# Conditioned convolution and gating mixer, then a top-4 mixture of 32 experts

A Trainium2 kernel in Tile, and a series of changes to it. Each change is traced through the code, then its result is given.

The kernel normalizes 256 tokens of width 1024, modulates them by a conditioning vector, runs a convolution and gating mixer, and forms the residual `x1` and the router input `h2`. The router turns expert counts into a list of jobs of at most 128 tokens; 31 jobs run in a static Python loop and up to eight more in `tc.If` blocks. For each job, one-hot matmuls gather tokens into `S`, streamed weight chunks give the gate, up and down products, and a weighted one-hot `ohT` scatters the job's output `ob` into `y`. Small work units queued in `waiting` and `active` are interleaved with the large matmuls by `tick` and `begin`, while DVE is under `tc.manual_schedule`. Tile supplies the semaphores and the slots of each tag, and a last normalization of `y` uses the statistics that `bn_stats` left in `bstf`.

## The inputs

The reference program's inputs, by name, type and shape:

~~~text
x: float32 [1, 256, 1024]
c: float32 [1, 1024]
w_mod: float32 [1, 1024, 6144]
b_mod: float32 [1, 6144]
w_in: float32 [1, 1024, 6144]
b_in: float32 [1, 6144]
conv_w: float32 [1, 31, 1024]
conv_b: float32 [1, 1024]
ln_a_g: float32 [1, 1024]
ln_a_b: float32 [1, 1024]
w_a: float32 [1, 1024, 1024]
b_a: float32 [1, 1024]
ln_v_g: float32 [1, 1024]
ln_v_b: float32 [1, 1024]
w_s: float32 [1, 8, 128, 128]
b_s: float32 [1, 8, 128]
w_b: float32 [1, 1024, 1024]
b_b: float32 [1, 1024]
w_out: float32 [1, 1024, 1024]
b_out: float32 [1, 1024]
post1_g: float32 [1, 1024]
post1_b: float32 [1, 1024]
w_router: float32 [1, 1024, 32]
b_router: float32 [1, 32]
w_gu: float32 [1, 32, 1024, 2048]
b_gu: float32 [1, 32, 2048]
w_dn: float32 [1, 32, 1024, 1024]
b_dn: float32 [1, 32, 1024]
post2_g: float32 [1, 1024]
post2_b: float32 [1, 1024]
~~~

## The kernel

This version passes the check below. Parts that the changes do not touch are left out, as marked.

~~~python
from contextlib import ExitStack
import concourse.bass as bass
import concourse.tile as tile
from concourse import mybir
from concourse.bass import ds
from concourse.masks import make_identity
from concourse._compat import with_exitstack
F32 = mybir.dt.float32
F32R = mybir.dt.float32r
I32 = mybir.dt.int32
U32 = mybir.dt.uint32
AF = mybir.ActivationFunctionType
ALU = mybir.AluOpType
ET = mybir.EngineType
PSUM = bass.MemoryType.PSUM
P = 128
T = 256
NT = 2
D = 1024
KC = 8
E = 32
TOPK = 4
TAPS = 31
PADL = TAPS - 1
NJOB = 40
NSTATIC = 31
NMAX = 39
GATED = (NSTATIC - 3) // 2 * 2 - 1
TAIL_JOBS = ((31, 32), (33, 34), (35, 36), (37, 38))
LN_EPS = 1e-5
ALPHA = float(2.0 ** 0.25)
SW_A = 1.702
OFF = 1000.0
C_CONVB, C_LNAG, C_LNAB, C_BA, C_BB, C_LNVG, C_LNVB, C_BIN = 31, 32, 33, 34, 35, 36, 37, 38
NPAR = 44
NAT_V = (0, 2, 3)
NAT_U = (0, 2, 3)
NAT_G = (0, 2, 3)
NAT_B = ()
NAT_A = ()
NAT_O = ()
NAT_E = ()
AHEAD = 2
MOD_DVE = (1, 3)
NSPL = 2
N_RAW, N_HI, N_LO = 4, 9, 5
MANUAL = {ET.DVE}
@with_exitstack
def kernel_body(ctx, tc, a, out):
    nc = tc.nc
    pe, ve, sc, gp, sp = nc.tensor, nc.vector, nc.scalar, nc.gpsimd, nc.sync
    const = ctx.enter_context(tc.tile_pool(name="const", bufs=1))
    rawp = ctx.enter_context(tc.tile_pool(name="rawp", bufs=N_RAW))
    hip = ctx.enter_context(tc.tile_pool(name="hip", bufs=N_HI))
    lop = ctx.enter_context(tc.tile_pool(name="lop", bufs=N_LO))
    a8 = ctx.enter_context(tc.tile_pool(name="a8", bufs=8))
    yap = ctx.enter_context(tc.tile_pool(name="yap", bufs=1))
    sm = ctx.enter_context(tc.tile_pool(name="sm", bufs=2))
    big = ctx.enter_context(tc.tile_pool(name="big", bufs=3, space=PSUM))
    msp = ctx.enter_context(tc.tile_pool(name="msp", bufs=2, space=PSUM))
    mix = ctx.enter_context(ExitStack())
    rows = mix.enter_context(tc.tile_pool(name="rows", bufs=5))
    tmp = mix.enter_context(tc.tile_pool(name="tmpm", bufs=2))
    uid = [0]
    def nm(s):
        uid[0] += 1
        return f"{s}_{uid[0]}"
    def A8(shape, dt=F32, name="a8"):
        return a8.tile(shape, dt, name=nm(name), tag="a8")
    def BIG():
        return big.tile([P, D], F32, name=nm("big"), tag="big")
    def MS():
        return msp.tile([P, 512], F32, name=nm("ms"), tag="ms")
    def ROW(name, n=P):
        return rows.tile([n, D], F32, name=nm(name), tag="row")
    def f(t):
        return t.bitcast(F32)
    def split(src, hi, lo):
        sc.copy(hi, src)
        ve.tensor_tensor(lo, src, f(hi), op=ALU.subtract)
    def raw_tile():
        return rawp.tile([P, 2 * D], F32, name=nm("raw"), tag="raw")
    def bc_ap(ap, n):
        return bass.AP(tensor=ap.tensor, offset=ap.offset, ap=[[0, P], [1, n]])
    def bcast_pair(n0, n1, eng):
        t = A8([P, 2, D], name="pair")
        for i, n in enumerate((n0, n1)):
            eng.dma_start(t[:, i], bc_ap(a[n], D))
        return t
    class Chunk:
        def __init__(self, load, native):
            self.load, self.native = load, native
            self.raw = self.hi = self.lo = None
    chunks = []
    issued = [0]
    def chunk(i):
        while issued[0] <= min(i + AHEAD, len(chunks) - 1):
# ... lines 98 to 100 left out
            if not c.native:
                c.hi, c.lo = [], []
                for q in range(NSPL):
                    n = 2 * D // NSPL
                    hi = hip.tile([P, n], F32R, name=nm("hi"), tag="hi")
                    lo = lop.tile([P, n], F32R, name=nm("lo"), tag="lo")
                    split(c.raw[:, q * n:(q + 1) * n], hi, lo)
                    for o in range(0, n, D):
                        c.hi.append(hi[:, o:o + D])
                        c.lo.append(lo[:, o:o + D])
        return chunks[i]
    def load_rows2(w, c0, ci):
        raw = raw_tile()
        sp.dma_start(raw.rearrange("p (k c) -> p k c", k=2),
                     w[ci * 256:(ci + 1) * 256, c0:c0 + D].rearrange("(k p) c -> p k c", p=P))
        return raw
    seq = {}
    def push_block(key, w, c0, native):
        seq[key] = len(chunks)
        for ci in range(4):
            chunks.append(Chunk(lambda ci=ci: load_rows2(w, c0, ci), ci in native))
    for b, nat in ((1, ()), (0, ()), (3, NAT_V), (2, NAT_U), (5, NAT_G), (4, NAT_G)):
        push_block(("in", b), a["w_in"][0], b * D, nat)
    push_block("b", a["w_b"][0], 0, NAT_B)
    push_block("a", a["w_a"][0], 0, NAT_A)
    push_block("out", a["w_out"][0], 0, NAT_O)
    st = [dict(gated=j >= GATED) for j in range(NMAX)]
    def expert_reg(j):
        if "e" not in st[j]:
            st[j]["e"] = sp.value_load(ints[0:1, j:j + 1], min_val=0, max_val=E - 1)
        return st[j]["e"]
    def load_gu(j, k):
        raw = raw_tile()
        if j == 0:
            src = a["w_gu"][0, 0, k * P:(k + 1) * P]
        else:
            src = a["w_gu"][0, ds(expert_reg(j), 1), k * P:(k + 1) * P].rearrange("o p c -> p (o c)")
        sp.dma_start(raw, src)
        return raw
    def load_dn(j, ci):
        raw = raw_tile()
        if j == 0:
            src = a["w_dn"][0, 0, ci * 256:(ci + 1) * 256].rearrange("(k p) c -> p k c", p=P)
        else:
            src = a["w_dn"][0, ds(expert_reg(j), 1), ci * 256:(ci + 1) * 256].rearrange("o (k p) c -> p (o k) c", p=P)
        sp.dma_start(raw.rearrange("p (k c) -> p k c", k=2), src)
        return raw
    def push_gu(j):
        seq["gu", j] = len(chunks)
        for k in range(KC):
            chunks.append(Chunk(lambda k=k: load_gu(j, k), k in NAT_E))
    def push_dn(j):
        seq["dn", j] = len(chunks)
        for ci in range(4):
            chunks.append(Chunk(lambda ci=ci: load_dn(j, ci), False))
    for j in range(NSTATIC):
        push_gu(j)
        if j:
            push_dn(j - 1)
    push_dn(NSTATIC - 1)
    crow = tmp.tile([KC, P], F32, name="crow", tag="m2")
    sp.dma_start(crow, a["c"][0].rearrange("(k p) -> k p", p=P))
    ident = const.tile([P, P], F32, name="ident")
    make_identity(nc, ident)
    ones = const.tile([P, P], F32, name="ones")
    gp.memset(ones, 1.0)
    csil = tmp.tile([KC, P], F32, name="csil", tag="m2")
    sc.activation(csil, crow, AF.Silu)
    condT = const.tile([P, KC], F32, name="condT")
    pc = MS()
    pe.transpose(pc[:, :KC], csil, ident[:KC, :KC])
    ve.tensor_copy(condT, pc[:, :KC])
    def mod_chunk(part, k):
        raw = raw_tile()
        sp.dma_start(raw, a["w_mod"][0, k * P:(k + 1) * P, part * 2048:(part + 1) * 2048])
        return raw
    def mod_acc(part):
        acc = A8([P, 2048], name="macc")
        gp.memset(acc, 0.0)
        gp.dma_start(acc[0:1], a["b_mod"][0:1, part * 2048:(part + 1) * 2048])
        return acc
    def mod_add(acc, raw, k):
        ve.scalar_tensor_tensor(acc, raw, condT[:, k:k + 1], acc, op0=ALU.mult, op1=ALU.add)
# ... lines 184 to 193 left out
    onesD = const.tile([P, P], F32, name="onesD")
    gp.memset(onesD, 1.0 / D)
    jp = tmp.tile([P, P], F32, name="jp", tag="m2")
    gp.iota(jp, pattern=[[1, P]], base=0, channel_multiplier=-1, allow_small_or_imprecise_dtypes=True)
    iota_s = const.tile([P, P], F32, name="iota_s")
    gp.iota(iota_s, pattern=[[1, P]], base=1, channel_multiplier=0, allow_small_or_imprecise_dtypes=True)
    pio = const.tile([P, 1], F32, name="pio")
    gp.iota(pio, pattern=[[0, 1]], base=0, channel_multiplier=1, allow_small_or_imprecise_dtypes=True)
    eps = const.tile([P, 1], F32, name="eps")
    gp.memset(eps, LN_EPS)
    rep = const.tile([E, P], F32, name="rep")
    gp.iota(rep.rearrange("p (q e) -> p q e", q=4), pattern=[[0, 4], [1, E]], base=0, channel_multiplier=-1,
            allow_small_or_imprecise_dtypes=True)
    gp.tensor_scalar(rep, rep, 0.0, None, op0=ALU.is_equal)
    hmask = const.tile([P, 2], F32, name="hmask")
# ... lines 209 to 211 left out
    triu = const.tile([P, P], F32, name="triu")
    gp.tensor_scalar(triu, jp, 0.0, None, op0=ALU.is_ge)
    strict = const.tile([E, E], F32, name="strict")
    gp.tensor_scalar(strict, jp[:E, :E], 0.0, None, op0=ALU.is_gt)
    dshift = const.tile([P, P], F32, name="dshift")
    gp.tensor_tensor(dshift, jp, jp, op=ALU.mult)
    gp.tensor_scalar(dshift, dshift, 4096.0, None, op0=ALU.is_equal)
    pio1 = const.tile([P, 1], F32, name="pio1")
    gp.tensor_scalar(pio1, pio, OFF + 1.0, None, op0=ALU.add)
    hi64 = const.tile([P, 1], F32, name="hi64")
    gp.tensor_scalar(hi64, pio, 64.0, -64.0, op0=ALU.is_ge, op1=ALU.mult)
    e0 = const.tile([E, 1], F32, name="e0")
    gp.tensor_scalar(e0, pio[:E], 0.0, None, op0=ALU.is_equal)
    iota_j = const.tile([E, NJOB], F32, name="iota_j")
    gp.tensor_scalar(iota_j, iota_s[:E, :NJOB], -1.0, None, op0=ALU.add)
    def ln_stats(src):
        bst = sm.tile([P, 2, 6], F32, name=nm("bst"), tag="bst")
        for i in range(2):
            ve.bn_stats(bst[:, i], src[:, i * 512:(i + 1) * 512])
        mv = sm.tile([P, 2], F32, name=nm("mv"), tag="mv")
        ve.bn_aggr(mv, bst)
        rs = sm.tile([P, 1], F32, name=nm("rs"), tag="rs")
        sc.activation(rs, mv[:, 1:2], AF.Sqrt, bias=eps, scale=1.0)
        ve.reciprocal(rs, rs)
        return mv[:, 0:1], rs
    def ln_plain(dst, src):
        mu, rs = ln_stats(src)
        ve.tensor_scalar(dst, src, mu, rs, op0=ALU.subtract, op1=ALU.mult)
    def ln_affine(dst, src, g, b):
        mu, rs = ln_stats(src)
        ve.scalar_tensor_tensor(dst, src, mu, g, op0=ALU.subtract, op1=ALU.mult)
        ve.scalar_tensor_tensor(dst, dst, rs, b, op0=ALU.mult, op1=ALU.add)
    def ln_sum(dst, p_, q_, g, b, junk):
        s1 = sm.tile([P, 1], F32, name=nm("s1"), tag="s1")
        ve.scalar_tensor_tensor(dst, p_, 1.0, q_, op0=ALU.mult, op1=ALU.add, accum_out=s1)
        ve.tensor_scalar(s1, s1, -1.0 / D, None, op0=ALU.mult)
        s2 = sm.tile([P, 1], F32, name=nm("s2"), tag="s2")
        sc.activation(junk, dst, AF.Square, bias=s1, scale=1.0, accum_out=s2)
        rs = sm.tile([P, 1], F32, name=nm("rs"), tag="rs")
        sc.activation(rs, s2, AF.Sqrt, bias=eps, scale=1.0 / D)
        ve.reciprocal(rs, rs)
        ve.scalar_tensor_tensor(dst, dst, s1, g, op0=ALU.add, op1=ALU.mult)
        ve.scalar_tensor_tensor(dst, dst, rs, b, op0=ALU.mult, op1=ALU.add)
    ps0, ps1 = BIG(), BIG()
    outs = [t_[:, n * 512:(n + 1) * 512] for t_ in (ps0, ps1) for n in range(2)]
    for k in range(KC):
        if k:
            raws.append(mod_chunk(0, k))
        if k == 2:
            for t in range(NT):
                ln_plain(xs[:, t], xs[:, t])
        if k in MOD_DVE:
            mod_add(acc, raws[k], k)
            continue
        if k == KC - 1:
            for n in range(4):
                pe.matmul(outs[n], lhsT=ones, rhs=acc[:, n * 512:(n + 1) * 512], start=False, stop=False)
        for n in (2, 3, 0, 1):
            pe.matmul(outs[n], lhsT=condT[:, k:k + 1].to_broadcast([P, P]), rhs=raws[k][:, n * 512:(n + 1) * 512],
                      start=k == 0, stop=k == KC - 1)
    for t in range(NT):
        ve.scalar_tensor_tensor(xs[:, t], ps1, 1.0, xs[:, t], op0=ALU.add, op1=ALU.mult)
        ve.tensor_tensor(xs[:, t], xs[:, t], ps0, op=ALU.add)
    hT = A8([P, KC, T], name="hT")
    hT_hi = A8([P, KC, T], F32R, "hThi")
    hT_lo = A8([P, KC, T], F32R, "hTlo")
    for kk in range(KC // 2):
        ps = MS()
        for i in range(2):
            k = kk * 2 + i
            for t in range(NT):
                pe.transpose(ps[:, i * T + t * P:i * T + (t + 1) * P], xs[:, t, k * P:(k + 1) * P], ident)
        k2s = slice(kk * 2, kk * 2 + 2)
        sc.copy(hT[:, k2s].rearrange("p k t -> p (k t)"), ps)
        split(hT[:, k2s], hT_hi[:, k2s], hT_lo[:, k2s])
    par = const.tile([P, KC, NPAR], F32, name="par")
    pt = MS()
    for k in range(KC):
        pe.transpose(pt[:, k * NPAR:(k + 1) * NPAR], prow[:, k * P:(k + 1) * P], ident[:NPAR, :NPAR])
    sc.copy(par, pt[:, :KC * NPAR].rearrange("p (k c) -> p k c", k=KC))
    def bcol(n, c):
        return par[:, n, c:c + 1]
    bgq = []
    def bg_step(budget):
        while bgq and budget > 0:
            cost, fn = bgq.pop(0)
            fn()
            budget -= cost
# ... lines 300 to 318 left out
    def z_block(b):
        return gemm_T(seq["in", b], hT, hT_hi, hT_lo)
    g1, sh2, sc2 = ROW("g1"), ROW("sh2"), ROW("sc2")
    g2c = const.tile([P, D], F32, name="g2c")
    modst = {}
    def mod1_add(k):
        if k == 0:
            modst["a1"] = mod_acc(1)
        mod_add(modst["a1"], mod_chunk(1, k), k)
    def mod1_fin():
        for h, r in enumerate((g1, sh2)):
            for n in range(2):
                ps = MS()
                c = h * D + n * 512
                pe.matmul(ps, lhsT=ones, rhs=modst["a1"][:, c:c + 512], start=True, stop=True)
                sc.copy(r[:, n * 512:(n + 1) * 512], ps)
    def mod_row_half(q, ci):
        raw = raw_tile()
        sp.dma_start(raw.rearrange("p (k c) -> p k c", k=2),
                     a["w_mod"][0, ci * 256:(ci + 1) * 256, q * D:(q + 1) * D].rearrange("(k p) c -> p k c", p=P))
        return raw
    def mod_sc2_add(ci):
        if ci == 0:
            modst["a2"] = ROW("sacc")
            gp.memset(modst["a2"], 0.0)
            gp.dma_start(modst["a2"][0:1], a["b_mod"][0:1, 4 * D:5 * D])
        raw = mod_row_half(4, ci)
        for k2 in range(2):
            mod_add(modst["a2"], raw[:, k2 * D:(k2 + 1) * D], 2 * ci + k2)
    def mod_sc2_fin():
        for n in range(2):
            ps = MS()
            pe.matmul(ps, lhsT=ones, rhs=modst["a2"][:, n * 512:(n + 1) * 512], start=True, stop=True)
            sc.activation(sc2[:, n * 512:(n + 1) * 512], ps, AF.Identity, bias=ones[:, 0:1], scale=1.0)
    def mod_g2(ci):
        if ci == 0:
            modst["g2"] = BIG()
            modst["b2"] = ROW("bg2", 1)
            gp.dma_start(modst["b2"], a["b_mod"][0:1, 5 * D:6 * D])
        pg = modst["g2"]
        raw = mod_row_half(5, ci)
        for k2 in range(2):
            k = 2 * ci + k2
            for n in range(2):
                pe.matmul(pg[:, n * 512:(n + 1) * 512], lhsT=condT[:, k:k + 1].to_broadcast([P, P]),
                          rhs=raw[:, k2 * D + n * 512:k2 * D + (n + 1) * 512], start=k == 0, stop=False)
        if ci == 3:
            for n in range(2):
                pe.matmul(pg[:, n * 512:(n + 1) * 512], lhsT=ones[0:1, :], rhs=modst["b2"][:, n * 512:(n + 1) * 512],
                          start=False, stop=True)
            sc.copy(g2c, pg)
# ... lines 370 to 376 left out
    ya = yap.tile([P, KC, PADL + T], F32, name="ya", tag="ya")
# ... lines 378 to 381 left out
    def conv(n, t0, t1):
        for t in range(t0, t1):
            if t == 0:
                ve.tensor_scalar(cT[:, n], ya[:, n, 0:T], bcol(n, 0), bcol(n, C_CONVB), op0=ALU.mult, op1=ALU.add)
            else:
                ve.scalar_tensor_tensor(cT[:, n], ya[:, n, t:t + T], bcol(n, t), cT[:, n], op0=ALU.mult, op1=ALU.add)
# ... lines 388 to 393 left out
    wsT = rows.tile([P, KC, P], F32, name="wsT", tag="row")
# ... lines 395 to 428 left out
    for gg in range(KC // 2):
        ps = MS()
        m2 = tmp.tile([P, 512], F32, name=nm("m2"), tag="m2")
# ... lines 432 to 456 left out
    rstd = tmp.tile([P, T], F32, name="rstd", tag="m2")
    def lna_mean():
        pm = MS()
        for n in range(KC):
            pe.matmul(pm[:, :T], lhsT=onesD, rhs=cT[:, n], start=n == 0, stop=n == KC - 1)
        for h in range(2):
            hs = slice(h * 4, h * 4 + 4)
            ve.tensor_tensor(cT[:, hs], cT[:, hs], pm[:, None, :T].to_broadcast([P, 4, T]), op=ALU.subtract)
            sc.activation(sq[:, hs], cT[:, hs], AF.Square)
    def lna_var():
        pv = MS()
        for n in range(KC):
            pe.matmul(pv[:, :T], lhsT=onesD, rhs=sq[:, n], start=n == 0, stop=n == KC - 1)
        sc.activation(rstd, pv[:, :T], AF.Sqrt, bias=eps, scale=1.0)
        ve.reciprocal(rstd, rstd)
    def lna_out(h):
        hs = slice(h * 4, h * 4 + 4)
        ve.tensor_tensor(cT[:, hs], cT[:, hs], rstd[:, None, :].to_broadcast([P, 4, T]), op=ALU.mult)
        for n in range(h * 4, h * 4 + 4):
            sc.activation(cT[:, n], cT[:, n], AF.Silu, bias=bcol(n, C_LNAB), scale=bcol(n, C_LNAG))
        split(cT[:, hs], ca_hi[:, hs], ca_lo[:, hs])
    bgq += [(9.0, lna_mean), (9.0, lna_var), (9.0, lambda: lna_out(0)), (9.0, lambda: lna_out(1))]
    z = gemm_T(seq["b"], uT, sb_hi, sb_lo)
    bg_step(100.0)
    bgq += [(2.3, lambda ci=ci: mod_sc2_add(ci)) for ci in range(4)] + [(0.0, mod_sc2_fin)]
    for n in range(KC):
        ve.scalar_tensor_tensor(sgb[:, n], z[n], bcol(n, C_BB), sgb[:, n], op0=ALU.add, op1=ALU.mult)
# ... lines 484 to 486 left out
    for n in range(KC):
        ve.scalar_tensor_tensor(sga[:, n], z[n], bcol(n, C_BA), sga[:, n], op0=ALU.add, op1=ALU.mult)
        if n % 2:
            n2 = slice(n - 1, n + 1)
            ve.tensor_tensor(sga[:, n2], sga[:, n2], sgb[:, n2], op=ALU.add)
            split(sga[:, n2], m_hi[:, n2], m_lo[:, n2])
    yo = [BIG(), BIG()]
    for ci in range(4):
# ... lines 495 to 512 left out
    gp.dma_start(bo, bc_ap(a["b_out"], D))
    p1 = bcast_pair("post1_g", "post1_b", gp)
    x1 = A8([P, NT, D], name="x1")
    gp.dma_start(x1, a["x"][0].rearrange("(t p) d -> p t d", p=P))
    ve.tensor_tensor(bo, bo, g1, op=ALU.mult)
    for t in range(NT):
        ve.scalar_tensor_tensor(x1[:, t], x1[:, t], ALPHA, bo, op0=ALU.mult, op1=ALU.add)
    h2 = A8([P, NT, D], name="h2")
    h2_hi = A8([P, NT, D], F32R, "h2hi")
    h2_lo = A8([P, NT, D], F32R, "h2lo")
    for t in range(NT):
        ve.tensor_tensor(h2[:, t], yo[t], g1, op=ALU.mult)
        ln_sum(x1[:, t], h2[:, t], x1[:, t], p1[:, 0], p1[:, 1], h2[:, t])
        mu, rs = ln_stats(x1[:, t])
        ve.scalar_tensor_tensor(h2[:, t], x1[:, t], mu, sc2, op0=ALU.subtract, op1=ALU.mult)
        ve.scalar_tensor_tensor(h2[:, t], h2[:, t], rs, sh2, op0=ALU.mult, op1=ALU.add)
        sc.copy(h2_hi[:, t], h2[:, t])
    mod_g2(0)
    wr = rows.tile([P, KC, P], F32, name="wr", tag="row")
    gp.memset(wr, 0.0)
    gp.dma_start(wr[:, :, 0:E], a["w_router"][0].rearrange("(k p) e -> p k e", p=P))
    br = const.tile([P, E], F32, name="br")
    gp.dma_start(br, bc_ap(a["b_router"], E))
    h2T = A8([P, KC, T], name="h2T")
    for kk in range(KC // 2):
        ps = MS()
        for i in range(2):
            k = kk * 2 + i
            for t in range(NT):
                pe.transpose(ps[:, i * T + t * P:i * T + (t + 1) * P], h2[:, t, k * P:(k + 1) * P], ident)
        sc.copy(h2T[:, kk * 2:kk * 2 + 2].rearrange("p k t -> p (k t)"), ps)
    pl = MS()
    for t in range(NT):
        for k in range(KC):
# ... lines 547 to 549 left out
    mask = const.tile([P, NT, E], F32, name="mask")
    comb = const.tile([P, NT, E], F32, name="comb")
    for t in range(NT):
        lg = sm.tile([P, E], F32, name=nm("lg"), tag="lg")
        ve.tensor_tensor(lg, pl[:, t * P:t * P + E], br, op=ALU.add)
        v8 = sm.tile([P, 8], F32, name=nm("v8"), tag="v8")
        ve.max(v8, lg)
        i8 = sm.tile([P, 8], U32, name=nm("i8"), tag="i8")
        ve.max_index(i8, v8, lg)
        i8f = sm.tile([P, 8], F32, name=nm("i8f"), tag="i8f")
# ... lines 560 to 563 left out
        ng = sm.tile([P, 1], F32, name=nm("ng"), tag="ng")
        ve.tensor_scalar(ng, v8[:, 0:1], -1.0, None, op0=ALU.mult)
        ex = sm.tile([P, E], F32, name=nm("ex"), tag="ex")
        sc.activation(ex, lg, AF.Exp, bias=ng, scale=1.0)
        su = sm.tile([P, 1], F32, name=nm("su"), tag="su")
        ve.scalar_tensor_tensor(ex, ex, 1.0, mask[:, t], op0=ALU.mult, op1=ALU.mult, accum_out=su)
        ve.reciprocal(su, su)
        ve.tensor_scalar(comb[:, t], ex, su, None, op0=ALU.mult)
    pcn = MS()
    for t in range(NT):
        pe.matmul(pcn[:E, 0:P], lhsT=mask[:, t], rhs=ones, start=t == 0, stop=t == NT - 1)
    cnt = const.tile([E, 1], F32, name="cnt")
    ve.tensor_copy(cnt, pcn[:E, 0:1])
    nj = const.tile([E, 1], F32, name="nj")
    ve.tensor_scalar(nj, cnt, 0.0, e0, op0=ALU.is_gt, op1=ALU.max)
    ve.scalar_tensor_tensor(nj, cnt, float(P), nj, op0=ALU.is_gt, op1=ALU.add)
    pst = MS()
    pe.matmul(pst[:E, 0:P], lhsT=strict, rhs=nj.to_broadcast([E, P]), start=True, stop=True)
    start = const.tile([E, 1], F32, name="start")
    ve.tensor_copy(start, pst[:E, 0:1])
    pr = MS()
    pe.matmul(pr[:, 0:E], lhsT=triu, rhs=mask[:, 0], start=True, stop=True)
    pe.matmul(pr[:, E:2 * E], lhsT=triu, rhs=mask[:, 1], start=True, stop=False)
    pe.matmul(pr[:, E:2 * E], lhsT=ones, rhs=mask[:, 0], start=False, stop=True)
    pos = const.tile([P, NT, E], F32, name="pos")
    ve.scalar_tensor_tensor(pos, pr[:, 0:2 * E].rearrange("p (t e) -> p t e", t=NT), OFF, mask, op0=ALU.add, op1=ALU.mult)
    endj = const.tile([E, 1], F32, name="endj")
    ve.tensor_tensor(endj, start, nj, op=ALU.add)
    J = const.tile([E, P], F32, name="J")
    gp.memset(J, 0.0)
    JR = const.tile([E, NJOB], F32R, name="JR")
    ge = sm.tile([E, NJOB], F32, name="ge", tag="ge")
    ve.tensor_scalar(ge, iota_j, start, None, op0=ALU.is_ge)
    ve.scalar_tensor_tensor(J[:, :NJOB], iota_j, endj, ge, op0=ALU.is_lt, op1=ALU.mult)
    rhs = const.tile([E, P], F32, name="jrhs")
    gp.memset(rhs, 0.0)
    bas = sm.tile([E, NJOB], F32, name="bas", tag="ge")
    ve.tensor_scalar(bas, iota_j, start, float(P), op0=ALU.subtract, op1=ALU.mult)
    ve.tensor_tensor(rhs[:, 0:NJOB], bas, J[:, :NJOB], op=ALU.mult)
    ncn = sm.tile([E, NJOB], F32, name="ncn", tag="ge")
    ve.tensor_scalar(ncn, bas, cnt, -1.0, op0=ALU.subtract, op1=ALU.mult)
    ve.tensor_tensor(rhs[:, NJOB:2 * NJOB], ncn, J[:, :NJOB], op=ALU.mult)
    ve.tensor_scalar(rhs[:, 2 * NJOB:3 * NJOB], J[:, :NJOB], pio[:E], None, op0=ALU.mult)
    ve.tensor_copy(rhs[:, 3 * NJOB:3 * NJOB + 1], nj)
    pb = MS()
    pe.matmul(pb[:, 0:P], lhsT=ones[:E, :], rhs=rhs, start=True, stop=True)
    bc = const.tile([P, P], F32, name="bc")
    ve.tensor_copy(bc, pb[:, 0:P])
    base_b = bc[:, 0:NJOB]
    fA = const.tile([P, NJOB], F32, name="fA")
    ve.tensor_scalar(fA, bc[:, NJOB:2 * NJOB], 64.0, None, op0=ALU.is_gt)
    posT = const.tile([E, T], F32R, name="posT")
    combT = const.tile([E, T], F32, name="combT")
    pp = MS()
    for t in range(NT):
        pe.transpose(pp[:E, t * P:(t + 1) * P], pos[:, t], ident)
        pe.transpose(pp[:E, T + t * P:T + (t + 1) * P], comb[:, t], ident)
    ve.tensor_copy(posT, pp[:E, 0:T])
    pj = MS()
    for t in range(NT):
        pe.matmul(pj[:, t * P:(t + 1) * P], lhsT=f(posT)[:, t * P:(t + 1) * P], rhs=J, start=True, stop=True)
    P1 = const.tile([P, NT, NJOB], F32, name="P1")
    PL = const.tile([P, NT, NJOB], F32, name="PL")
    offl = sm.tile([P, NJOB], F32, name="offl", tag="off")
    ve.tensor_scalar(offl, fA, 3936.0, 64.0, op0=ALU.mult, op1=ALU.add)
    for t in range(NT):
        ve.scalar_tensor_tensor(P1[:, t], pj[:, t * P:t * P + NJOB], -OFF, base_b, op0=ALU.add, op1=ALU.subtract)
        ve.tensor_tensor(PL[:, t], P1[:, t], offl, op=ALU.add)
    ints = const.tile([1, 2 * NJOB + 1 + NJOB // 2], I32, name="ints")
# ... lines 633 to 635 left out
    fB = const.tile([P, NJOB], F32, name="fB")
    ve.tensor_scalar(fB, bc[:, NJOB:2 * NJOB], 64.0, None, op0=ALU.is_le)
    tgtA = const.tile([P, NJOB], F32, name="tgtA")
    ve.tensor_scalar(tgtA, base_b, pio1, None, op0=ALU.add)
    tgt = const.tile([P, NJOB], F32, name="tgt")
    ve.scalar_tensor_tensor(tgt, fB, hi64, tgtA, op0=ALU.mult, op1=ALU.add)
    ve.tensor_copy(JR, J[:, :NJOB])
    ve.tensor_copy(combT, pp[:E, T:2 * T])
    mod_g2(2)
    mod_g2(3)
    braw = A8([P, D], name="braw")
    for r in range(4):
        gp.dma_start(braw[r * E:(r + 1) * E], a["b_gu"][0, :, (r % 2) * D:(r % 2 + 1) * D])
    ve.tensor_scalar(braw, braw, hmask[:, 1:2], None, op0=ALU.add)
    bgu = const.tile([P, D], F32R, name="bgu")
    ve.tensor_copy(bgu, braw)
    ve.tensor_tensor(bgu[64:P], braw[64:P], f(bgu)[64:P], op=ALU.subtract)
    pq = MS()
    pe.matmul(pq[:, 0:P], lhsT=rep, rhs=J, start=True, stop=True)
    JQ = const.tile([P, NJOB, 2, 2], F32, name="JQ")
    for h in range(2):
        ve.tensor_scalar(JQ[:, :, h, 0], pq[:, 0:NJOB], hmask[:, h:h + 1], None, op0=ALU.mult)
        ve.tensor_tensor(JQ[:, :, h, 1], JQ[:, :, h, 0], fA, op=ALU.mult)
    for t in range(NT):
        ve.tensor_tensor(h2_lo[:, t], h2[:, t], f(h2_hi)[:, t], op=ALU.subtract)
    bdn = A8([E, D], name="bdn")
    gp.dma_start(bdn, a["b_dn"][0])
    y = A8([P, NT, D], name="y")
    mix.close()
    tmp = ctx.enter_context(tc.tile_pool(name="tmp", bufs=2))
    def mm512(outs, lhsT, w, start=False, stop=False):
        for n, o in enumerate(outs):
            pe.matmul(o, lhsT=lhsT, rhs=w[:, n * 512:(n + 1) * 512], start=start, stop=stop)
    def halves(t_):
        return [t_[:, n * 512:(n + 1) * 512] for n in range(2)]
    def gather(p):
        js = [j for j in (2 * p, 2 * p + 1) if j < NMAX]
        oh = tmp.tile([P, NT, 2 * P], F32R, name=nm("oh"), tag="oh", bufs=2)
        ol = tmp.tile([P, NT, 2 * P], F32R, name=nm("ol"), tag="ol", bufs=1)
        S = A8([P, KC, 2, P], F32R, "S")
        for t in range(NT):
# ... lines 677 to 679 left out
        for i, j in enumerate(js):
            sel = tmp.tile([P, 2, 2, 64], F32R, name=nm("sel"), tag="sel", bufs=3)
            gp.tensor_copy(sel, JQ[:, j, :, :, None].to_broadcast([P, 2, 2, 64]))
            st[j].update(S=S, i=i, oh=oh, sel=sel.rearrange("p h a s -> p h (a s)"))
        def unit(kk):
            box = []
            def mm():
                box.append(MS())
                for i in range(2):
                    k = kk * 2 + i
                    for q, (hs, o_) in enumerate(((h2_hi, oh), (h2_lo, ol))):
                        for t in range(NT):
                            pe.matmul(box[0][:, i * T:(i + 1) * T], lhsT=hs[:, t, k * P:(k + 1) * P], rhs=o_[:, t],
                                      start=q == 0 and t == 0, stop=q == 1 and t == NT - 1)
            return [mm, lambda: sc.copy(S[:, kk * 2:kk * 2 + 2].rearrange("p k i s -> p (k i s)"), box[0])]
        return [unit(kk) for kk in range(KC // 2)]
    def gather_lo(p):
        S3 = A8([P, KC, 2, P], F32R, "S3")
        for j in (2 * p, 2 * p + 1):
            if j < NMAX:
                st[j]["S3"] = S3
        oh = st[2 * p]["oh"]
        fl = ints[0:1, 2 * NJOB + 1 + p:2 * NJOB + 2 + p]
        rv = nc.values_load(fl, engines=(ET.PE, ET.Activation), min_val=0, max_val=2)
        with tc.If(rv > 0):
            for kk in range(KC // 2):
                ps = MS()
                for i in range(2):
                    k = kk * 2 + i
                    for t in range(NT):
                        pe.matmul(ps[:, i * T:(i + 1) * T], lhsT=h2_lo[:, t, k * P:(k + 1) * P], rhs=oh[:, t],
                                  start=t == 0, stop=t == NT - 1)
                sc.copy(S3[:, kk * 2:kk * 2 + 2].rearrange("p k i s -> p (k i s)"), ps)
    def slot_weights(j, target):
        box = []
        def mm():
            box.append(MS())
            pe.matmul(box[0][:, 0:T], lhsT=JR[:, j:j + 1].to_broadcast([E, P]), rhs=posT, start=True, stop=True)
            pe.matmul(box[0][:, T:2 * T], lhsT=J[:, j:j + 1].to_broadcast([E, P]), rhs=combT, start=True, stop=True)
        def out_():
            st[j]["ohT"] = ohT = tmp.tile([P, T], F32, name=nm("ohT"), tag="ohT", bufs=3)
            sc.mul(ohT, box[0][:, T:2 * T], 1.0 / SW_A)
            ve.scalar_tensor_tensor(ohT, box[0][:, 0:T], target[:, j:j + 1], ohT, op0=ALU.is_equal, op1=ALU.mult)
        return [mm, out_]
    def gate_up_out(s):
        s["g"] = g = yap.tile([P, 2 * D], F32, name=nm("g"), tag="ya")
        for n in range(2):
            sc.copy(g[:, n * D:(n + 1) * D], s["ps"][n])
    waiting, active = [], []
    def tick():
        for u_ in active:
            u_.pop(0)()
        active[:] = [u_ for u_ in active if u_]
    def begin():
        if waiting and not active:
            u_ = waiting.pop(0)
            u_.pop(0)()
            if u_:
                active.append(u_)
    def flush():
        while waiting or active:
            tick()
            begin()
    def flush_active():
        while active:
            tick()
    def run_gu(j):
        s = st[j]
        s["ps"] = [BIG(), BIG()]
        S, i = s["S"], s["i"]
        outs = [halves(t_) for t_ in s["ps"]]
        todo = []
        for k in range(KC):
            ck = chunk(seq["gu", j] + k)
            tick()
            todo.append((k, ck))
            for h in range(2):
                if ck.native:
                    mm512(outs[h], f(S)[:, k, i], ck.raw[:, h * D:(h + 1) * D], start=k == 0)
                else:
                    mm512(outs[h], S[:, k, i], ck.hi[h], start=k == 0)
            if not ck.native:
                for h in range(2):
                    mm512(outs[h], S[:, k, i], ck.lo[h])
            begin()
            if k % 2 == 0:
                continue
            with tc.If(s["a"] > 0):
                for kk, ck in todo:
                    for h in range(2):
                        if ck.native:
                            mm512(outs[h], f(s["S3"])[:, kk, i], ck.raw[:, h * D:(h + 1) * D])
                        else:
                            mm512(outs[h], s["S3"][:, kk, i], ck.hi[h])
            todo = []
        for h in range(2):
            mm512(outs[h], s["sel"][:, h], bgu, stop=True)
        active.append([lambda: gate_up_out(s)])
    def swiglu_in(pss, x):
        r = slice(x * 64, x * 64 + 64)
        gt = tmp.tile([P, 4, 64], F32, name=nm("gt"), tag="gt", bufs=2)
        ut = tmp.tile([P, 4, 64], F32, name=nm("ut"), tag="ut", bufs=1)
        ve.tensor_scalar(gt, pss[0][:, :, r], 7.0, None, op0=ALU.min)
        sc.activation(gt, gt, AF.Silu, scale=SW_A)
        ve.tensor_scalar(ut, pss[1][:, :, r], 8.0, -6.0, op0=ALU.min, op1=ALU.max)
        return gt, ut
    def swiglu_out(dst, gu):
        dst = gu[0] if dst is None else dst
        ve.tensor_tensor(dst, gu[1], gu[0], op=ALU.mult)
        return dst
    def to_channels(g, rhs_, hh):
        pss = []
        for part in range(2):
            ps = MS()
            for i in range(4):
                c = part * KC + hh * 4 + i
                pe.matmul(ps[:, i * P:(i + 1) * P], lhsT=g[:, c * P:(c + 1) * P], rhs=rhs_, start=True, stop=True)
            pss.append(ps.rearrange("p (c s) -> p c s", c=4))
        return pss
    def fold_units(j):
        s = st[j]
        def unit(hh):
            c4 = slice(hh * 4, hh * 4 + 4)
            box = []
            def mm():
                if hh == 0:
                    s["Sd"] = A8([P, 2, KC, P], F32R, "Sd")
                    s["fold"] = fold = tmp.tile([P, P], F32, name=nm("fold"), tag="fold")
                    gp.tensor_scalar(fold, dshift, fB[:, j:j + 1], None, op0=ALU.mult)
                    gp.tensor_tensor(fold, fold, ident, op=ALU.add)
                box.append(to_channels(s["g"], s["fold"], hh))
            def act1():
                box.append(swiglu_in(box[0], 0))
            def act2():
                Sd = s["Sd"]
                act = swiglu_out(None, box[1])
                sc.copy(Sd[:, 0, c4, 0:64], act)
                ve.tensor_tensor(Sd[:, 0, c4, 64:P], act, f(Sd)[:, 0, c4, 0:64], op=ALU.subtract)
                with tc.If(s["av"] > 0):
                    act = swiglu_out(None, swiglu_in(box[0], 1))
                    sc.copy(Sd[:, 1, c4, 0:64], f(Sd)[:, 0, c4, 64:P])
                    sc.copy(Sd[:, 0, c4, 64:P], act)
                    ve.tensor_tensor(Sd[:, 1, c4, 64:P], act, f(Sd)[:, 0, c4, 64:P], op=ALU.subtract)
            return [mm, act1, act2]
        return [unit(hh) for hh in range(2)]
    def run_dn(j):
        s = st[j]
        pd = BIG()
        outs = halves(pd)
        Sd = s["Sd"]
        todo = []
        for ci in range(4):
            ck = chunk(seq["dn", j] + ci)
            tick()
            for h in range(2):
                k = 2 * ci + h
                todo.append((k, ck.hi[h]))
                mm512(outs, Sd[:, 0, k], ck.hi[h], start=k == 0)
                if k < KC - 1:
                    mm512(outs, Sd[:, 0, k], ck.lo[h])
            begin()
            if ci % 2 == 0:
                continue
            with tc.If(s["a"] > 0):
                for k, hi in todo:
                    mm512(outs, Sd[:, 1, k], hi)
            todo = []
        mm512(outs, Sd[:, 0, KC - 1], ck.lo[1], stop=True)
        active.append([lambda: dn_out(s, pd)])
    def dn_out(s, pd):
        s["ob"] = tmp.tile([P, D], F32, name=nm("ob"), tag="ob", bufs=2)
        if s["gated"]:
            ve.tensor_tensor(s["ob"], pd, g2c, op=ALU.mult)
        else:
            sc.copy(s["ob"], pd)
    bstf = const.tile([P, NT, 2, 6], F32, name="bstf")
    def scatter_units(js):
        fin = js[0] >= NSTATIC - 1
        def unit(t, n):
            yy = y[:, t, n * 512:(n + 1) * 512]
            box = []
            def add():
                ve.tensor_tensor(yy, yy, box[0], op=ALU.add)
                if fin:
                    ve.bn_stats(bstf[:, t, n], yy)
            def mm():
                box.append(MS())
                for i, j in enumerate(js):
                    pe.matmul(box[0], lhsT=st[j]["ohT"][:, t * P:(t + 1) * P], rhs=st[j]["ob"][:, n * 512:(n + 1) * 512],
                              start=i == 0, stop=i == len(js) - 1)
            return [mm, add]
        return [unit(t, n) for t in range(NT) for n in range(2)]
    def start_units():
        def unit(t, n):
            box = []
            def mm():
                box.append(MS())
                pe.matmul(box[0], lhsT=combT[:, t * P:(t + 1) * P], rhs=bdn[:, n * 512:(n + 1) * 512],
                          start=True, stop=True)
            return [mm, lambda: sc.copy(y[:, t, n * 512:(n + 1) * 512], box[0])]
        return [unit(t, n) for t in range(NT) for n in range(2)]
    def gate_units():
        def unit(t):
            ve.tensor_tensor(y[:, t], y[:, t], g2c, op=ALU.mult)
            ve.scalar_tensor_tensor(y[:, t], x1[:, t], ALPHA, y[:, t], op0=ALU.mult, op1=ALU.add)
        return [[lambda t=t: unit(t)] for t in range(NT)]
    def flags(j):
        fl = ints[0:1, NJOB + 1 + j:NJOB + 2 + j]
        st[j]["a"] = pe.value_load(fl, min_val=0, max_val=1)
        st[j]["av"] = nc.values_load(fl, engines=(ET.DVE, ET.Activation), min_val=0, max_val=1)
    with tc.manual_schedule(engines=MANUAL):
        waiting += gather(0)
        flush()
        gather_lo(0)
        unsc = []
        last = NSTATIC - 1
        for j in range(NSTATIC):
            flags(j)
            waiting += fold_units(j - 1) if j else start_units()
            if j % 2 == 1 and j + 1 < NSTATIC:
                waiting += gather((j + 1) // 2)
            if j % 2 == 0 and j:
                waiting += scatter_units(unsc)
                unsc = []
                if j == GATED + 1:
                    waiting += gate_units()
            if j:
                waiting.append(slot_weights(j - 1, tgt))
            run_gu(j)
            if j == 0:
                flush()
                continue
            if j % 2 == 1 and j + 1 < NSTATIC:
                flush_active()
                gather_lo((j + 1) // 2)
            if j == last:
                flush()
                waiting += fold_units(last)
            run_dn(j - 1)
            unsc.append(j - 1)
        flush_active()
        p2 = bcast_pair("post2_g", "post2_b", gp)
        waiting += [slot_weights(last, tgt)] + scatter_units(unsc)
        run_dn(last)
        waiting += scatter_units([last])
        flush()
    def tail_job(j):
        s = st[j]
        oh = tmp.tile([P, NT, 2 * P], F32R, name=nm("oh"), tag="oh", bufs=2)
        for t in range(NT):
            for h in range(2):
                gp.tensor_scalar(oh[:, t, h * P:(h + 1) * P], iota_s, P1[:, t, j:j + 1], None, op0=ALU.is_equal)
        S = A8([P, KC, 2 * P], F32, "St")
        for kk in range(KC // 2):
            ps = MS()
            for i in range(2):
                k = kk * 2 + i
                for q, hs in enumerate((h2_hi, h2_lo)):
                    for t in range(NT):
                        pe.matmul(ps[:, i * T:(i + 1) * T], lhsT=hs[:, t, k * P:(k + 1) * P], rhs=oh[:, t],
                                  start=q == 0 and t == 0, stop=q == 1 and t == NT - 1)
            sc.copy(S[:, kk * 2:kk * 2 + 2].rearrange("p k s -> p (k s)"), ps)
        s["ps"] = [BIG(), BIG()]
        outs = [halves(t_) for t_ in s["ps"]]
        for k in range(KC):
            raw = load_gu(j, k)
            for h in range(2):
                mm512(outs[h], S[:, k, 0:P], raw[:, h * D:(h + 1) * D], start=k == 0)
        sel = tmp.tile([P, 2, 2, 64], F32R, name=nm("sel"), tag="sel", bufs=3)
        gp.tensor_copy(sel, JQ[:, j, :, 0:1, None].to_broadcast([P, 2, 2, 64]))
        for h in range(2):
            mm512(outs[h], sel[:, h].rearrange("p a s -> p (a s)"), bgu, stop=True)
        gate_up_out(s)
        aT = A8([P, KC, P], F32, "aT")
        for hh in range(2):
            pss = to_channels(s["g"], ident, hh)
            for x in range(2):
                swiglu_out(aT[:, hh * 4:hh * 4 + 4, x * 64:x * 64 + 64], swiglu_in(pss, x))
        pd = BIG()
        for ci in range(4):
            raw = load_dn(j, ci)
            for k2 in range(2):
                k = ci * 2 + k2
                mm512(halves(pd), aT[:, k], raw[:, k2 * D:(k2 + 1) * D], start=k == 0, stop=k == KC - 1)
        dn_out(s, pd)
        waiting.append(slot_weights(j, tgtA))
        waiting.extend(scatter_units([j]))
        flush()
    njr = nc.values_load(ints[0:1, NJOB:NJOB + 1], min_val=0, max_val=NMAX)
    for js in TAIL_JOBS:
        with tc.If(njr > js[0]):
            for j in js:
                tail_job(j)
    for t in range(NT):
        mv = sm.tile([P, 2], F32, name=nm("mv"), tag="mv")
        ve.bn_aggr(mv, bstf[:, t])
        rs = sm.tile([P, 1], F32, name=nm("rs"), tag="rs")
        sc.activation(rs, mv[:, 1:2], AF.Sqrt, bias=eps, scale=1.0)
        ve.reciprocal(rs, rs)
        ve.scalar_tensor_tensor(y[:, t], y[:, t], mv[:, 0:1], p2[:, 0], op0=ALU.subtract, op1=ALU.mult)
        for n in range(2):
            ns = slice(n * 512, (n + 1) * 512)
            ve.scalar_tensor_tensor(y[:, t, ns], y[:, t, ns], rs, p2[:, 1, ns], op0=ALU.mult, op1=ALU.add)
            sp.dma_start(out[0, t * P:(t + 1) * P, ns], y[:, t, ns])
_INS = ["x", "c", "w_mod", "b_mod", "w_in", "b_in", "conv_w", "conv_b", "ln_a_g", "ln_a_b", "w_a", "b_a",
        "ln_v_g", "ln_v_b", "w_s", "b_s", "w_b", "b_b", "w_out", "b_out", "post1_g", "post1_b",
        "w_router", "b_router", "w_gu", "b_gu", "w_dn", "b_dn", "post2_g", "post2_b"]
def kernel(**inputs):
# ... lines 988 to 993 left out
    for name in _INS:
        v = _np.ascontiguousarray(inputs[name])
        arrays[f"in_{name}_dram"] = v
        args[name] = nc.dram_tensor(f"in_{name}_dram", v.shape, mybir.dt.from_np(v.dtype), kind="ExternalInput").ap()
    o = nc.dram_tensor("out_0_dram", (1, T, D), F32, kind="ExternalOutput").ap()
# ... lines 999 to 1003 left out
~~~

## The check

Each version is built for the chip and then run in the instruction-level simulator with its race detector on. The run must end, and the outputs must be finite and agree with the reference within bounds. A version can fail by a data race (a PSUM bank conflict among them), a semaphore race, a deadlock, NaN or inf, wrong values, a read of memory that it has not written, or a refusal by the build. The simulator fills memory that was never written with NaN and refuses most reads of bytes that still belong to an earlier tile. Tile gives a tile its slot at its first write; tiles of one tag take their slots in the order in which the code first writes them, while other ready work may be reordered; a deadlock over slots is found when the kernel is built.

## Change 1, to the kernel above

~~~diff
--- before.py
+++ after.py
@@ -901,8 +901,6 @@
             if j % 2 == 0 and j:
                 waiting += scatter_units(unsc)
                 unsc = []
-                if j == GATED + 1:
-                    waiting += gate_units()
             if j:
                 waiting.append(slot_weights(j - 1, tgt))
             run_gu(j)
~~~

The change deletes the two lines of the static loop that append `gate_units()` to `waiting` at `j == GATED + 1`, leaving its definition and the `gated` flag in `st` as they were. Two things are to be checked: whether every job's output summed into `y` is still scaled by `g2c` exactly once, and whether `ALPHA` times `x1` is still added to `y` before `bn_stats` reads it.

`GATED` is (31 - 3) // 2 * 2 - 1 = 27. `dn_out` therefore multiplies `pd` by `g2c` for jobs 27 and above and runs `sc.copy(s["ob"], pd)` for jobs 0 to 26. `scatter_units` adds each `ob` into `y`, on top of the `combT` by `bdn` product that `start_units` copied there. At `j == 28` the list `unsc` is [25, 26], so the deleted append stood right behind the last unscaled scatter. Without it the `bdn` term and jobs 0 to 26 carry no `g2c`, jobs 27 to 38 carry one, and `y` sums both kinds.

`ALPHA` times `x1` enters `y` in `unit(t)` of `gate_units`, which is now defined and never called. For `js` = [30], `fin` is 30 >= 30, so `ve.bn_stats(bstf[:, t, n], yy)` reads a `y` that lacks the residual, and the final loop normalizes that sum with those statistics. Every byte of `y` is still written and every wait still met, so the run ends with finite values that are wrong for all tokens.

Verdict: it gives wrong values.

Result: the version gave wrong values.

~~~text
output 0 (1, 256, 1024): relative error 1.402e+00 (under 2e-2 is asked for); farthest at (0, 162, 619): -0.5220034122467041 for 9.610334396362305
~~~

## Change 2, to the kernel above

~~~diff
--- before.py
+++ after.py
@@ -260,7 +260,7 @@
         if k == 2:
             for t in range(NT):
                 ln_plain(xs[:, t], xs[:, t])
-        if k in MOD_DVE:
+        if k in (1, 3, 5):
             mod_add(acc, raws[k], k)
             continue
         if k == KC - 1:
@@ -522,11 +522,10 @@
     h2_lo = A8([P, NT, D], F32R, "h2lo")
     for t in range(NT):
         ve.tensor_tensor(h2[:, t], yo[t], g1, op=ALU.mult)
-        ln_sum(x1[:, t], h2[:, t], x1[:, t], p1[:, 0], p1[:, 1], h2[:, t])
-        mu, rs = ln_stats(x1[:, t])
-        ve.scalar_tensor_tensor(h2[:, t], x1[:, t], mu, sc2, op0=ALU.subtract, op1=ALU.mult)
-        ve.scalar_tensor_tensor(h2[:, t], h2[:, t], rs, sh2, op0=ALU.mult, op1=ALU.add)
-        sc.copy(h2_hi[:, t], h2[:, t])
+        ve.tensor_tensor(x1[:, t], x1[:, t], h2[:, t], op=ALU.add)
+        ln_affine(x1[:, t], x1[:, t], p1[:, 0], p1[:, 1])
+        ln_affine(h2[:, t], x1[:, t], sc2, sh2)
+        split(h2[:, t], h2_hi[:, t], h2_lo[:, t])
     mod_g2(0)
     wr = rows.tile([P, KC, P], F32, name="wr", tag="row")
     gp.memset(wr, 0.0)
@@ -656,8 +655,6 @@
     for h in range(2):
         ve.tensor_scalar(JQ[:, :, h, 0], pq[:, 0:NJOB], hmask[:, h:h + 1], None, op0=ALU.mult)
         ve.tensor_tensor(JQ[:, :, h, 1], JQ[:, :, h, 0], fA, op=ALU.mult)
-    for t in range(NT):
-        ve.tensor_tensor(h2_lo[:, t], h2[:, t], f(h2_hi)[:, t], op=ALU.subtract)
     bdn = A8([E, D], name="bdn")
     gp.dma_start(bdn, a["b_dn"][0])
     y = A8([P, NT, D], name="y")
~~~

The change moves `k == 5` of the first modulation product to `mod_add`, replaces `ln_sum` and the written-out second normalization by `ln_affine` calls, and forms `h2_lo` in that loop through `split`. Two things are to be checked: whether `acc` holds the `k == 5` product before the `ones` matmuls read it, and whether `h2_lo` can take an `a8` slot at its earlier first write.

The loop visits `k` in order, and for 1, 3 and 5 it runs `mod_add(acc, raws[k], k)` and continues. The `ones` matmuls that read `acc` come in iteration `k == KC - 1`, which is 7, two iterations after the update for 5. Tile tracks `acc` as a read after a write, so they wait for it. The `condT` matmuls run for 0, 2, 4, 6 and 7, with `start` at 0 and `stop` at 7, so each `k` enters once.

`ln_affine` takes its statistics before it overwrites `x1`, then forms (src - mu) * g * rs + b, the same formula as the removed lines. From `p1` on, the `a8` tiles are first written in the order `p1`, `x1`, `h2`, `h2_hi`, `h2_lo`, `h2T`, `braw`, `bdn`. Eight names fit eight slots even with none released. At its first write `h2_lo` is the fifth; counting `m_hi` and `m_lo` as still being read makes seven. `split` subtracts the rounded copy just as the removed later loop did, and the last read of `h2` moves earlier, to the transposes, so behind `bdn` the live tiles are those of the kernel above.

Verdict: it passes the check.

Result: the version passed the check.

## Change 3, to the kernel above

~~~diff
--- before.py
+++ after.py
@@ -124,7 +124,7 @@
     push_block("b", a["w_b"][0], 0, NAT_B)
     push_block("a", a["w_a"][0], 0, NAT_A)
     push_block("out", a["w_out"][0], 0, NAT_O)
-    st = [dict(gated=j >= GATED) for j in range(NMAX)]
+    st = [dict(last=j >= NSTATIC - 1) for j in range(NMAX)]
     def expert_reg(j):
         if "e" not in st[j]:
             st[j]["e"] = sp.value_load(ints[0:1, j:j + 1], min_val=0, max_val=E - 1)
@@ -848,7 +848,7 @@
         active.append([lambda: dn_out(s, pd)])
     def dn_out(s, pd):
         s["ob"] = tmp.tile([P, D], F32, name=nm("ob"), tag="ob", bufs=2)
-        if s["gated"]:
+        if s["last"]:
             ve.tensor_tensor(s["ob"], pd, g2c, op=ALU.mult)
         else:
             sc.copy(s["ob"], pd)
@@ -878,11 +878,6 @@
                           start=True, stop=True)
             return [mm, lambda: sc.copy(y[:, t, n * 512:(n + 1) * 512], box[0])]
         return [unit(t, n) for t in range(NT) for n in range(2)]
-    def gate_units():
-        def unit(t):
-            ve.tensor_tensor(y[:, t], y[:, t], g2c, op=ALU.mult)
-            ve.scalar_tensor_tensor(y[:, t], x1[:, t], ALPHA, y[:, t], op0=ALU.mult, op1=ALU.add)
-        return [[lambda t=t: unit(t)] for t in range(NT)]
     def flags(j):
         fl = ints[0:1, NJOB + 1 + j:NJOB + 2 + j]
         st[j]["a"] = pe.value_load(fl, min_val=0, max_val=1)
@@ -901,8 +896,6 @@
             if j % 2 == 0 and j:
                 waiting += scatter_units(unsc)
                 unsc = []
-                if j == GATED + 1:
-                    waiting += gate_units()
             if j:
                 waiting.append(slot_weights(j - 1, tgt))
             run_gu(j)
@@ -914,12 +907,16 @@
                 gather_lo((j + 1) // 2)
             if j == last:
                 flush()
-                waiting += fold_units(last)
+                waiting += fold_units(last) + [slot_weights(last, tgt)]
             run_dn(j - 1)
             unsc.append(j - 1)
         flush_active()
         p2 = bcast_pair("post2_g", "post2_b", gp)
-        waiting += [slot_weights(last, tgt)] + scatter_units(unsc)
+        waiting += scatter_units(unsc)
+        flush()
+        for t in range(NT):
+            ve.tensor_tensor(y[:, t], y[:, t], g2c, op=ALU.mult)
+            ve.scalar_tensor_tensor(y[:, t], x1[:, t], ALPHA, y[:, t], op0=ALU.mult, op1=ALU.add)
         run_dn(last)
         waiting += scatter_units([last])
         flush()
~~~

The change scales by `g2c` in `dn_out` only from the last static job on, replaces `gate_units` by inline gating of `y` before `run_dn(last)`, and queues `slot_weights(last, tgt)` earlier. Two things are to be checked: whether `y` holds every ungated job's scatter, and no gated one, when it is multiplied, and whether the three `ohT` slots suffice for the earlier `slot_weights`.

`NSTATIC - 1` is 30, so `dn_out` scales jobs 30 to 38 and copies jobs 0 to 29. Even iterations scatter [0] at 2, [1, 2] at 4, and so on to [27, 28] at 30, which leaves `unsc` = [29]. After the loop `flush_active()` runs the pending `dn_out` of job 29, `scatter_units([29])` is queued, and `flush()` empties both lists. The inline multiply and `ALPHA` add follow, and `run_dn(last)` comes after them. All are accesses of `y` in code order, which Tile keeps. So `y` holds jobs 0 to 29 when it is scaled, and job 30, scaled in `dn_out`, is added afterwards, where `fin` is true.

The `flush()` at `j == last` finishes the scatter of [27, 28], the last reader of their `ohT`. Only job 29's is live, so `slot_weights(last, tgt)` takes the second of three. `x1` lives longer: `x1`, `h2_hi`, `h2_lo`, `y`, `S`, `S3` and two `Sd` make eight `a8` slots, and `p2` follows into one that `run_gu(30)` frees. The multiply-add releases `x1` before the tail, whose pairs need four.

Verdict: it passes the check.

Result: the version passed the check.

## Change 4, on top of change 3

~~~diff
--- before.py
+++ after.py
@@ -25,8 +25,7 @@
 NJOB = 40
 NSTATIC = 31
 NMAX = 39
-GATED = (NSTATIC - 3) // 2 * 2 - 1
-TAIL_JOBS = ((31, 32), (33, 34), (35, 36), (37, 38))
+TAIL_JOBS = ((31,), (32, 33), (34, 35, 36, 37, 38))
 LN_EPS = 1e-5
 ALPHA = float(2.0 ** 0.25)
 SW_A = 1.702
~~~

The change deletes the constant `GATED` and regroups the tail jobs from four pairs into groups of one, two and five, each under one `tc.If`. Two things are to be checked: whether a job at or above the runtime count `njr` adds exactly zero to `y` when its group runs, and whether five `tail_job` bodies in one `tc.If` find their tile slots and `expert_reg` registers.

A job `j` at or above `njr` satisfies `start <= j < endj` for no expert, so column `j` of `J` and `JR` is zero. Both products in `slot_weights` are then zero, while `tgtA` is 1001 plus the partition, so `is_equal` yields 0 and `ohT` is zero. `P1` is -1000, which matches no `iota_s` value from 1 to 128, so `S` is zero; the bias selector is formed from column `j` of `J`, so it and `ob` are zero as well. Such a job adds exactly zero.

Each `tail_job` first-writes two `a8` tiles, `St` and `aT`: two for (31,), four for (32, 33) and ten for the group of five. Tile schedules a `tc.If` as one unit and starts it only when enough slots for its body are free; ten tiles are more than the eight slots of the tag. Four are held: `h2_hi` and `h2_lo` are read inside the body, `y` is updated there and read in the final loop, and `p2` is read in the final loop. The first two groups fit the remaining four. The third also needs the slot of `p2`, whose last reads lie behind it, so it never starts: a deadlock at build.

Verdict: it deadlocks.

Result: the version deadlocked.

~~~text
DeadlockException: Deadlock detected!
Tile St_3233_16718 (needed by I-16712, BassTileConditionalBlock from kernel.py::966) is waiting for a slot of tag 'a8' of pool 'a8' (bufs=8); only 4 of that tag's slots are held (by h2hi_255_2391, h2lo_256_2392, pair_3080_15957, y_304_2649), but this control-flow block can't start until as many are free as its body uses.
If the tiles on a line above must be live at the same time, raise bufs= for their tag or give some of them another tag.
  line 995, in kernel: with _tile.TileContext(nc) as tc:
~~~

## Change 5, on top of change 2

~~~diff
--- before.py
+++ after.py
@@ -260,7 +260,7 @@
         if k == 2:
             for t in range(NT):
                 ln_plain(xs[:, t], xs[:, t])
-        if k in (1, 3, 5):
+        if k in MOD_DVE:
             mod_add(acc, raws[k], k)
             continue
         if k == KC - 1:
~~~

The change restores `MOD_DVE` as the condition in the first modulation loop, so that `k == 5` goes through the matmuls on `raws[5]` and no longer through `mod_add`. Two things are to be checked: whether each `k` enters `ps0` and `ps1` exactly once, by `acc` or by a matmul, and whether the `rawp` slots are released in time for the later `mod_chunk` loads.

`MOD_DVE` is (1, 3), so `mod_add` folds those two products into `acc`, and the other six, 0, 2, 4, 5, 6 and 7, reach the `condT` matmuls. At `k == 7` the four `ones` matmuls add `acc` once with `start=False, stop=False`, just before the closing matmul. `ps0` and `ps1` are 4 KiB per partition each, so each of the four `outs` is one 2 KiB bank. The Trainium skill's page "PSUM — Partial Sum Buffer" says a first matmul clears the written bits of its bank and later ones add. Only `k == 0` starts each bank, so every `k` enters exactly once.

`rawp` has four slots, and each `raws[k]` is read only in iteration `k`: `raws[5]` by four matmuls on `outs`, which wait for its load. With four slots, `raws[5]` waits until two of the five tiles before it have been read, by `mod_add` or by earlier matmuls, and later raw tiles may wait for `raws[5]`. Those matmuls need no later chunk, so no load waits on itself. The `ln_affine` and `split` lines are untouched.

Verdict: it passes the check.

Result: the version passed the check.

## Change 6, to the kernel above

~~~diff
--- before.py
+++ after.py
@@ -901,8 +901,6 @@
             if j % 2 == 0 and j:
                 waiting += scatter_units(unsc)
                 unsc = []
-                if j == GATED + 1:
-                    waiting += gate_units()
             if j:
                 waiting.append(slot_weights(j - 1, tgt))
             run_gu(j)
@@ -912,16 +910,18 @@
             if j % 2 == 1 and j + 1 < NSTATIC:
                 flush_active()
                 gather_lo((j + 1) // 2)
-            if j == last:
-                flush()
-                waiting += fold_units(last)
             run_dn(j - 1)
             unsc.append(j - 1)
-        flush_active()
+        flush()
+        last = NSTATIC - 1
         p2 = bcast_pair("post2_g", "post2_b", gp)
-        waiting += [slot_weights(last, tgt)] + scatter_units(unsc)
+        waiting += fold_units(last) + [slot_weights(last, tgt)]
+        if len(unsc) > 1:
+            waiting += scatter_units(unsc)
+            unsc = []
+        flush()
         run_dn(last)
-        waiting += scatter_units([last])
+        waiting += scatter_units(unsc + [last])
         flush()
     def tail_job(j):
         s = st[j]
~~~

The change drops the queued `gate_units()`, moves the last job's `fold_units` after the static loop, and scatters a single leftover job together with `last`. Two things are to be checked: whether `y` still gets `ALPHA` times `x1` and one `g2c` factor for each job, and whether `fin`, taken from `js[0]`, is true for the scatter that must fill `bstf`.

`GATED` is still 27, so `dn_out` copies jobs 0 to 26 unscaled and scales jobs 27 and above. The deleted append at `j == 28` was the call that multiplied `y` by `g2c` and added `ALPHA` times `x1`. `y` therefore mixes unscaled and scaled jobs and has no residual. That fault shows only in the final values.

At `j == 30` the units for [27, 28] are queued and `unsc` is emptied; `run_dn(29)` then leaves `unsc` = [29]. Its length is 1, so `if len(unsc) > 1` is not taken, and the last call is `scatter_units([29, 30])`. There `fin = js[0] >= NSTATIC - 1` is 29 >= 30, false, so all four units skip `ve.bn_stats(bstf[:, t, n], yy)`. The earlier calls had smaller `js[0]`.

The remaining writers of `bstf` sit under `tc.If(njr > js[0])`, lowest `js[0]` 31, so a routing that fits the 31 static jobs runs none. `ve.bn_aggr(mv, bstf[:, t])` then reads bytes that nothing wrote. This read precedes the output stores, so it is met before the wrong sum.

Verdict: it reads memory that it has not written, or goes out of bounds.

Result: the version read memory that it had not written, or went out of bounds.

~~~text
RuntimeError: Attempt to read data for sbuf tensor bstf_2655 (id: 303) accessed memory that's uninitialized
~~~
